# A change to a kernel

A Trainium2 kernel in Tile. Each change is traced through the code before it is run; then its result is given, and at the end why.

## The inputs

From the reference program:

~~~python
D_MODEL = 1024
BATCH = 1
SEQ = 1024
DEPTH = 1
DEC_BATCH = 8
DEC_SEQ = 16
PAST_LEN = 512
CHUNK = 64
BAND_CHUNKS = 8
WINDOW = BAND_CHUNKS * CHUNK
ATT_HEADS = 16
ATT_HEAD_DIM = 64
ATT_WIDTH = ATT_HEADS * ATT_HEAD_DIM
MAX_REL = 256
SSD_WIDTH = 2 * D_MODEL
SSD_HEAD_DIM = 64
SSD_HEADS = SSD_WIDTH // SSD_HEAD_DIM
SSD_GROUPS = 4
SSD_STATE = 128
CONV_WIDTH = 4
CONV_CH = SSD_WIDTH + 2 * SSD_GROUPS * SSD_STATE
N_BRANCH = 2
EPS = 1e-6
IN_SIZES = (ATT_WIDTH, ATT_WIDTH, ATT_WIDTH, ATT_WIDTH, SSD_WIDTH, CONV_CH, SSD_HEADS, N_BRANCH * D_MODEL)
IN_DIM = sum(IN_SIZES)
IN_SPLITS = tuple(int(v) for v in np.cumsum(IN_SIZES)[:-1])
kernel_name = "hybrid_chunkband_ssd_streaming_step"
_drawn_inputs = setup_inputs
def setup_inputs(seed: int = 0) -> dict:
    key = jax.random.key(seed)
    ks = jax.random.split(key, 32)
    f32 = jnp.float32
    rows = min(WINDOW, PAST_LEN)
    nrm = lambda k, shp, sc: jax.random.normal(k, shp, f32) * sc
    dt0 = jnp.exp(jax.random.uniform(ks[20], (DEPTH, SSD_HEADS), f32, np.log(1e-3), np.log(1e-1)))
    return {
        "x_prompt": nrm(ks[0], (BATCH, SEQ, D_MODEL), 1.0),
        "x_sample": nrm(ks[1], (DEC_BATCH, DEC_SEQ, D_MODEL), 1.0),
        "c_prompt": nrm(ks[2], (BATCH, D_MODEL), 1.0),
        "c_sample": nrm(ks[3], (DEC_BATCH, D_MODEL), 1.0),
        "cache_k": nrm(ks[4], (DEPTH, DEC_BATCH, rows, ATT_HEADS, ATT_HEAD_DIM), 1.0),
        "cache_v": nrm(ks[5], (DEPTH, DEC_BATCH, rows, ATT_HEADS, ATT_HEAD_DIM), 1.0),
        "state_conv": nrm(ks[6], (DEPTH, DEC_BATCH, CONV_WIDTH - 1, CONV_CH), 1.0),
        "state_ssm": nrm(ks[7], (DEPTH, DEC_BATCH, SSD_HEADS, SSD_HEAD_DIM, SSD_STATE), 0.5),
        "norm_g": 1.0 + nrm(ks[8], (DEPTH, D_MODEL), 0.02),
        "w_ada": nrm(ks[9], (DEPTH, D_MODEL, 3 * D_MODEL), 0.5 * D_MODEL ** -0.5),
        "b_ada": nrm(ks[10], (DEPTH, 3 * D_MODEL), 0.01),
        "w_in": nrm(ks[11], (DEPTH, D_MODEL, IN_DIM), D_MODEL ** -0.5),
        "q_norm_g": 1.0 + nrm(ks[12], (DEPTH, ATT_HEAD_DIM), 0.02),
        "k_norm_g": 1.0 + nrm(ks[13], (DEPTH, ATT_HEAD_DIM), 0.02),
        "rel_bias": nrm(ks[14], (DEPTH, ATT_HEADS, 2 * MAX_REL + 1), 0.1),
        "w_att_proj": nrm(ks[15], (DEPTH, ATT_WIDTH, D_MODEL), ATT_WIDTH ** -0.5),
        "conv_w": nrm(ks[16], (DEPTH, CONV_WIDTH, CONV_CH), CONV_WIDTH ** -0.5),
        "conv_b": nrm(ks[17], (DEPTH, CONV_CH), 0.01),
        "dt_bias": dt0 + jnp.log(-jnp.expm1(-dt0)),
        "a_log": jnp.log(jax.random.uniform(ks[18], (DEPTH, SSD_HEADS), f32, 1.0, 16.0)),
        "d_skip": 1.0 + nrm(ks[19], (DEPTH, SSD_HEADS), 0.1),
        "ssd_norm_g": 1.0 + nrm(ks[21], (DEPTH, SSD_WIDTH), 0.02),
        "w_ssd_proj": nrm(ks[22], (DEPTH, SSD_WIDTH, D_MODEL), SSD_WIDTH ** -0.5),
        "w_out": nrm(ks[23], (DEPTH, D_MODEL, D_MODEL), D_MODEL ** -0.5),
    }
def setup_inputs(seed=0):
    import zlib
    import numpy as np
    out = dict(_drawn_inputs(seed))
    spreads = {}
    factors = {'cache_k': 8.0,
     'cache_v': 7.56,
     'q_norm_g': 8.0,
     'k_norm_g': 2.81,
     'rel_bias': 8.0,
     'conv_b': 3.789,
     'd_skip': 4.985,
     'ssd_norm_g': 8.0}
    for name, (base, spread) in spreads.items():
        noise = np.random.default_rng([zlib.crc32(name.encode()), seed]).standard_normal(out[name].shape)
        drawn = base * np.exp(spread * noise) if base else spread * noise
        out[name] = __import__('jax').numpy.asarray(drawn.astype(out[name].dtype))
    for name, factor in factors.items():
        out[name] = (out[name] * factor).astype(out[name].dtype)
    return out
~~~

## The kernel

This version passes the check below. Parts that the changes do not touch are left out, as marked.

~~~python
from contextlib import ExitStack
import concourse.bass as bass
import concourse.tile as tile
from concourse import mybir
from concourse._compat import with_exitstack
F32 = mybir.dt.float32
F32R = mybir.dt.float32r
U16 = mybir.dt.uint16
F16 = mybir.dt.float16
AF = mybir.ActivationFunctionType
ALU = mybir.AluOpType
P = 128
D = 1024
KT = D // P
NP = 1024
NB = 8
NS = 16
NT = NP + NB * NS
G3 = NT // 3
NH = 16
HD = 64
NU = NH // 2
NPAIR = 16
NG = 4
PPG = NPAIR // NG
NCV = 24
HALO = 3
RW = HALO + NP + NB * (HALO + NS)
EPS = 1e-6
AHEAD = 2
GATED = (0, 1, 2, 5, 6, 9, 10, 11, 13, 14)
BIG = -1e30
TURN = 9000
COLS = 53184
QCOLS = 1024
VCOLS = 6 * 1024
RCOLS = 16 * NT + 4 * 1024 + 1280 + 32
FCOLS = COLS - RCOLS - QCOLS - VCOLS
NQ = 3 * P
NQL = NQ + 32
C_ID, C_U, C_UB, C_ONE, C_BLK, C_BM, C_SEL, C_S4, C_BM4 = 0, 128, 256, 384, 512, 640, 648, 680, 712
NCONST = 716
PARAMS = [("norm_g", KT), ("b_ada", 24), ("conv_w", NCV * 4), ("conv_b", NCV), ("qk_g", 2), ("dskip", NPAIR),
          ("ssd_g", NPAIR), ("dt_bias", 32), ("a_log", 32)]
NPAR = sum(w for _, w in PARAMS)
class NoSlot(Exception):
    pass
class Arena:
    def __init__(self, base, cols):
        self.base = base
        self.cols = cols
        self.live = {}
        self.freed = []
        self.tags = {}
        self.clock = 0
        self.now = [0.0]
    def set_layout(self, start, spec):
        slots = {}
        at = start
        for tag, n, size in spec:
            slots[tag] = []
            for _ in range(n):
                slots[tag].append((at, size))
                at += size
        assert at <= self.cols, at
        return slots
    def alloc(self, slots, tag, cols, cold=None):
        best = None
        for at, size in slots[tag]:
            assert cols <= size, (tag, cols, size)
            if any(a < at + size and at < a + s for a, s in self.live.items()):
                continue
            age = 0
            warm = False
            for a, s, t, x, w in self.freed:
                if a < at + size and at < a + s:
                    age = max(age, t)
                    warm = warm or x == cold and self.now[0] < w + 25000
            if warm:
                continue
            if best is None or age < best[0]:
                best = (age, at, size)
        if best is None:
            raise NoSlot(f"{tag}: {sorted(self.live.items())}")
        _, at, size = best
        self.live[at] = size
        self.tags[at] = tag
        return at
    def release(self, at):
        size = self.live.pop(at)
        self.clock += 1
        self.freed = [x for x in self.freed if not (at <= x[0] and x[0] + x[1] <= at + size)]
        self.freed.append((at, size, self.clock, self.tags[at], self.now[0]))
class Buf:
    def __init__(self, arena, at, cols):
        self.arena, self.at, self.cols = arena, at, cols
        v = arena.base[:, at:at + cols]
        if v.dtype == F32R:
            self.r, self.ap = v, v.bitcast(F32)
        else:
            self.ap = v
    def free(self):
        self.arena.release(self.at)
@with_exitstack
def trunk_kernel(ctx: ExitStack, tc: tile.TileContext, h):
    nc = tc.nc
    sb = ctx.enter_context(tc.tile_pool(name="sb", bufs=1))
    psd = ctx.enter_context(tc.tile_pool(name="psd", bufs=3, space=bass.MemoryType.PSUM))
    psg = ctx.enter_context(tc.tile_pool(name="psg", bufs=3, space=bass.MemoryType.PSUM))
    pss = ctx.enter_context(tc.tile_pool(name="pss", bufs=1, space=bass.MemoryType.PSUM))
    drp = ctx.enter_context(tc.tile_pool(name="drp", bufs=1, space=bass.MemoryType.DRAM))
    base = sb.tile([P, FCOLS], F32, name="arena")
    arena = Arena(base, FCOLS)
    rbase = sb.tile([P, RCOLS], F32R, name="rarena")
    rarena = Arena(rbase, RCOLS)
    class Part:
        def __init__(self, name, cols, side):
            self.name, self.cols, self.side = name, cols, side
            self.arena, self.pool = Arena(None, cols), None
        def phase(self, name, dtype):
            assert not self.arena.live
            self.close()
            with tc.using_default_side(self.side):
                self.pool = tc.tile_pool(name=f"{self.name}_{name}", bufs=1)
                self.arena.base = self.pool.__enter__().tile([P, self.cols], dtype, name=f"{self.name}a_{name}")
        def close(self):
            if self.pool is not None:
                self.pool.__exit__(None, None, None)
# ... lines 129 to 134 left out
    def nm(s):
        uid[0] += 1
        return f"{s}{uid[0]}"
    def pg(cols=512):
        return psg.tile([P, 512], F32, tag="g", name=nm("g"))[:, :cols]
    fixed = [0]
    def fix(cols):
        a = fixed[0]
        fixed[0] += cols
        return base[:, a:a + cols]
    cst = fix(NCONST)
    cpar = fix(NPAR)
    par, at = {}, 0
# ... lines 148 to 150 left out
    sel_r = rbase[:, RCOLS - 32:]
    silc = fix(KT * 32)
    modt = fix(24 * 9)
    amod = fix(KT * 9)
    cwh, cbh = par["conv_w"], par["conv_b"]
    nega = fix(32)
# ... lines 157 to 171 left out
    XW = 3 * 288 + 2 * 256
    L_RAW = arena.set_layout(fixed[0], [("raw", 2, 1024)])
    L_ATT = arena.set_layout(Z0, [("Q", 1, 16 * P), ("T", 5, NT), ("S", 10, 640), ("U", 2, 640), ("K", 4, 512), ("q", 1, 256), ("d", 1, 256),
                                  ("k", 1, 128), ("p", 1, 128), ("n", 2, 36 + 3 * 16), ("t", 6, 14)])
    L_ATT["Z"] = L_ATT["T"][2:]
    L_SSD = arena.set_layout(Z0, [("X", 1, XW), ("R", 2, 1184), ("t", 8, 36), ("pad", 1, 576), ("T", 9, NT), ("Y", 1, 1184), ("H", 1, 1024),
                                  ("g", 3, G3)])
    L_HEAD = dict(L_SSD, T=[x for x in L_SSD["T"] if x[0] + x[1] <= Z0 + 7 * NT])
    L_START = arena.set_layout(Z0, [("T", 11, NT), ("ada", 5, 1024), ("e", 2, 256)])
    L_TAIL = arena.set_layout(Z0, [("T", 15, NT)])
    L_SM = arena.set_layout(Z0 + 15 * NT, [("e", 2, 384)])
    L_H = rarena.set_layout(H0, [("h", 16, NT)])
    L_W = rarena.set_layout(W0, [("w", 4, 1024)])
    L_WA = rarena.set_layout(W0, [("w", 2, 1024)])
    L_QR = rarena.set_layout(W0 + 2 * 1024, [("q", 3, 1024)])
    L_Q = qarena.set_layout(0, [("q", 1, 1024)])
    L_ST = rarena.set_layout(W0 + 4 * 1024, [("b", 4, P), ("s", 2, P), ("x", 2, 2 * P)])
    L_W3 = varena.set_layout(0, [("w", 2, 3 * 1024)])
    L_W7 = varena.set_layout(0, [("w", 2, 7 * NQL)])
    L_QS = qarena.set_layout(0, [("ada", 1, 1024)])
    L_VA = varena.set_layout(0, [("ada", 6, 1024)])
    L_VT = varena.set_layout(0, [("T", 5, 1184)])
    v_open = [False]
    def alloc(lay, tag, cols, cold=None):
        if lay is L_Q:
            try:
                return alloc(L_QR, tag, cols)
            except NoSlot:
                pass
        if lay is L_SSD and tag == "H":
            try:
                return Buf(qarena, qarena.alloc(L_QS, "ada", cols), cols)
            except NoSlot:
                pass
        if lay is L_Q or lay is L_QS:
            return Buf(qarena, qarena.alloc(lay, tag, cols), cols)
        if lay is L_W3 or lay is L_W7 or lay is L_VT or lay is L_VA:
            return Buf(varena, varena.alloc(lay, tag, cols), cols)
        if lay is L_H or lay is L_W or lay is L_WA or lay is L_QR or lay is L_ST:
            return Buf(rarena, rarena.alloc(lay, tag, cols, cold), cols)
        if (lay is L_SSD or lay is L_HEAD or lay is L_TAIL) and tag == "T" or lay is L_HEAD and tag == "Y":
            if v_open[0]:
                try:
                    return alloc(L_VT, "T", cols)
                except NoSlot:
                    pass
        return Buf(arena, arena.alloc(lay, tag, cols), cols)
# ... lines 219 to 221 left out
    def walloc(lay, tag, cols):
        while True:
            try:
                return alloc(lay, tag, cols)
            except NoSlot as x:
                blocked[0] = str(x)
                yield None
# ... lines 229 to 250 left out
    late = tc.keep_in_program_order
    att_d = drp.tile([NU, P, NT], F32, name="att_d")
    y_d = drp.tile([NPAIR, P, NT], F32, name="y_d")
    acs_d = drp.tile([32, NT], F32, name="acs_d")
    eacs_d = drp.tile([32, NT], F32, name="eacs_d")
    gate_d = drp.tile([16, P, NT], F32, name="gate_d")
    def rsqrt_small(v):
        late(nc.gpsimd.memset(v[2], -0.5))
        nc.gpsimd.tensor_tensor(v[1], v[0], v[2], ALU.pow)
        for _ in range(2):
            nc.gpsimd.tensor_tensor(v[2], v[1], v[1], ALU.mult)
            nc.gpsimd.tensor_tensor(v[2], v[2], v[0], ALU.mult)
            nc.gpsimd.tensor_scalar(v[2], v[2], -0.5, 1.5, ALU.mult, ALU.add)
            nc.gpsimd.tensor_tensor(v[1], v[1], v[2], ALU.mult)
    jobs, parts = [], []
    wraw, wsplit = {}, {}
    loaded = [0]
    hold = [False]
    def job(*raw):
        jobs.append([len(parts) + i for i in range(len(raw))])
        parts.extend(raw)
    def w_ahead():
        while not hold[0] and loaded[0] < len(parts) and len(wraw) < 2:
            b = alloc(L_RAW, "raw", 1024)
            x = parts[loaded[0]]
            dma(b.ap[:, :x.shape[1]], x)
            wraw[loaded[0]] = b
            loaded[0] += 1
# ... lines 279 to 298 left out
        wsplit[i][2] = j + 1
        w_ahead()
    def w_split_last(i, keep):
        n = NQL
        if i not in wsplit:
            hi = alloc(L_W7, "w", 7 * n)
            wsplit[i] = [hi, alloc(L_W7, "w", 7 * n), 0]
        hi, lo, j = wsplit[i]
        if j == 3:
            row = alloc(L_WA, "w", 1024)
            wsplit[i].append(row)
        w_ahead()
        b = wraw.pop(jobs[i][j])
        pieces = [(hi.r, hi.ap, lo.r, 2 * j * n, 0, 2 * n if j < 3 else n)]
        if j == 3:
            pieces.append((row.r, row.ap, row.r[:, n:], 0, n, n))
        for h_, f_, l_, o, r, w in pieces:
            keep(nc.scalar.activation(h_[:, o:o + w], b.ap[:, r:r + w], AF.Copy))
            keep(nc.vector.tensor_tensor(l_[:, o:o + w], b.ap[:, r:r + w], f_[:, o:o + w], ALU.subtract))
        b.free()
        wsplit[i][2] = j + 1
        w_ahead()
    def w_left(i):
        return i < len(jobs) and (i not in wsplit or wsplit[i][2] < len(jobs[i]))
    def get_w(i):
        while w_left(i):
            w_split(i)
        return wsplit[i][:2]
    def w_wait(i):
        while w_left(i):
            try:
                w_split(i)
            except NoSlot as x:
                blocked[0] = str(x)
                yield None
        return wsplit[i][:2]
    def w_next(i, keep=lambda x: x):
        if w_left(i + 1):
            try:
                w_split(i + 1, keep, "q")
            except NoSlot:
                pass
    def w_done(i):
        hi, lo = wsplit.pop(i)[:2]
        if i not in handed:
            hi.free()
            lo.free()
    handed = set()
    def w_over(i, k):
        c = {3: slice(0, 512), 5: slice(512, 768), 7: slice(768, 1024)}[k]
        if k == 3:
            w_next(i)
            if i + 1 >= len(jobs) or i + 1 in wsplit or len(jobs[i]) > 1 or len(jobs[i + 1]) > 1 or jobs[i + 1][0] not in wraw:
                return
            handed.add(i)
            wsplit[i + 1] = wsplit[i][:2] + [1]
        elif i not in handed:
            return
        hi, lo, _ = wsplit[i + 1]
        b = wraw[jobs[i + 1][0]]
        nc.scalar.activation(hi.r[:, c], b.ap[:, c], AF.Copy)
        nc.vector.tensor_tensor(lo.r[:, c], b.ap[:, c], hi.ap[:, c], ALU.subtract)
        if k == 7:
            wraw.pop(jobs[i + 1][0]).free()
            w_ahead()
    widx = [0]
    att_left = [2 * NU]
    job(h["wall"][0])
    for u in range(NU - 1):
        job(*(h["wall"][1 + 4 * u + i] for i in range(3)))
        job(h["wall"][4 + 4 * u])
    job(*(h["wlast"][i] for i in range(4)))
    jobs_att = [len(jobs)]
    for x in [h["wall"][i] for i in range(29, 85)] + [h["watt"][i] for i in range(8)] + [h["wssd"][i] for i in range(16)] \
            + [h["wout"][i] for i in range(8)]:
        job(x)
    def dense(ops, evict, nk=KT, outs=1, last=False, wide=False, order=(0, 1, 2), other=False):
        i = widx[0]
        widx[0] += 1
        hi, lo = yield from w_wait(i)
        if len(jobs[min(i + 1, len(jobs) - 1)]) > 3:
            w_next(i)
        def mm(ps, o, g, k, parts=(0, 1)):
            tok = slice(g * G3, (g + 1) * G3)
            wc = slice((k * outs + o) * P, (k * outs + o + 1) * P)
            kh, kl = ops[k]
            if 0 in parts:
                nc.tensor.matmul(ps, hi.r[:, wc], kh.r[:, tok], start=k == 0, stop=False)
                nc.tensor.matmul(ps, hi.r[:, wc], kl.r[:, tok], start=False, stop=False)
            if 1 in parts:
                nc.tensor.matmul(ps, lo.r[:, wc], kh.r[:, tok], start=False, stop=k == nk - 1)
        for o in range(outs):
            if wide or (last and o == outs - 1):
                if wide or other:
                    acc = [pg(G3) for _ in range(3)]
                else:
                    acc = [psd.tile([P, G3], F32, tag="d", name=nm("d")) for _ in range(3)]
                for k in range(nk):
                    while len(ops) <= k:
                        blocked[0] = "operand"
                        yield None
                    for g in range(3):
                        mm(acc[g], o, g, k)
                        if k == nk - 1:
                            yield from evict(o, g, slice(g * G3, (g + 1) * G3), acc[g]) or ()
                        yield 3 * 162.5
                    if last and o == outs - 1:
                        for x in ops[k]:
                            x.free()
                    if k == 2 and o == 0:
                        w_next(i)
                continue
            for g in order:
                ps = psd.tile([P, G3], F32, tag="d", name=nm("d"))
                for k in range(nk):
                    while len(ops) <= k:
                        blocked[0] = "operand"
                        yield None
                    mm(ps, o, g, k)
                    if nk == KT and g == order[-1] and k in (3, 5, 7):
                        w_over(i, k)
                    yield 3 * 162.5
                yield from evict(o, g, slice(g * G3, (g + 1) * G3), ps) or ()
                if o == 0 and (g == 0 or len(jobs[min(i + 1, len(jobs) - 1)]) > 1):
                    w_next(i)
        w_done(i)
    def dense_tok(evict):
        i = widx[0]
        widx[0] += 1
        hi, lo = yield from w_wait(i)
        n = NQ if len(jobs[i]) == 3 else NQL
        for t in range(9):
            ps = pg(n) if i == 1 and t == 2 else psd.tile([P, n], F32, tag="d", name=nm("d"))
            tok = slice(t * P, (t + 1) * P)
            ks = [7, 0, 1, 2, 3, 4, 5, 6] if n == NQL and t == 8 else range(KT)
            for j, k in enumerate(ks):
                if n == NQL and k == 7:
                    row = wsplit[i][3]
                    wh, wl = row.r[:, :n], row.r[:, n:2 * n]
                else:
                    wh, wl = hi.r[:, k * n:(k + 1) * n], lo.r[:, k * n:(k + 1) * n]
                kh, kl = hops[k]
                nc.tensor.matmul(ps, kh.r[:, tok], wh, start=j == 0, stop=False)
                nc.tensor.matmul(ps, kh.r[:, tok], wl, start=False, stop=False)
                nc.tensor.matmul(ps, kl.r[:, tok], wh, start=False, stop=j == KT - 1)
                yield 3 * 173.0 * n / NQ
                if n == NQL and t == 8 and k == 7:
                    row.free()
                    w_next(i, late)
            yield from evict(t, ps)
            if t in (2, 4, 6):
                w_next(i, late)
        w_done(i)
    ct_ = alloc(L_START, "e", 256)
    dma(ct_.ap, h["cT"])
    xs_in = []
    for k in range(KT):
        b = alloc(L_START, "T", NT)
        dma(b.ap, h["xT"][k])
        xs_in.append(b)
    dma(cst, h["const"])
    dma(cpar, h["par"])
    wada = []
    def ada_load(k):
        ws = [alloc(L_VA if 2 < k < 6 else L_QS if (k, i) == (2, 1) else L_START, "ada", 1024) for i in range(2)]
        for i, w in enumerate(ws):
            dma(w.ap, h["wada1"][k][:, i * 1024:(i + 1) * 1024])
        wada.append(ws)
    ada_load(0)
    w01 = [alloc(L_W, "w", 1024) for _ in range(2)]
    wsplit[0] = w01 + [1]
    hold[0] = True
    wraw[0] = alloc(L_RAW, "raw", 1024)
    dma(wraw[0].ap, parts[0])
    loaded[0] = 1
    for k in range(1, 6):
        ada_load(k)
    nc.vector.memset(eps1, EPS)
    late(nc.scalar.activation(silc, ct_.ap, AF.Tanh, scale=0.5))
    late(nc.scalar.activation(eps2, eps1, AF.Sqrt))
    late(nc.vector.scalar_tensor_tensor(silc, silc, 1.0, ct_.ap, ALU.add, ALU.mult))
    ct_.free()
    late(nc.vector.tensor_scalar(silc, silc, 0.5, None, ALU.mult))
    hhi = [alloc(L_H, "h", NT) for _ in range(KT)]
    hlo = [alloc(L_H, "h", NT) for _ in range(KT)]
    hops = list(zip(hhi, hlo))
    m3 = modt.rearrange("p (j b) -> p j b", b=9)
    a3 = amod.rearrange("p (j b) -> p j b", b=9)
    s3 = silc.rearrange("p (j b) -> p j b", b=32)
    groups = [slice(g * G3, (g + 1) * G3) for g in range(3)]
    NO = 48
    acc = alloc(L_START, "T", NT)
    sq = [alloc(L_START, "T", NT) for _ in range(2)]
    pa = pg(9 * NO)
    pf = pg()
    late(nc.scalar.activation(acc.ap, xs_in[0].ap, AF.Square))
    FILL = {3: ((True, 384, (0, 1, 2, 3, 4, 5)),),
            4: ((False, 512, (0, 1, 2, 3)),),
            5: ((True, 512, (4, 4, 4, 5)),),
            6: ((True, 288, (0, 1, 2, 3, 4, 5)),),
            7: ((False, 384, (0, 1, 2, 3)), (False, 256, (4, 5, 4, 5)), (True, 384, (6, 7, 6, 7)))}
    fill = [alloc(L_W, "w", 1024), alloc(L_RAW, "raw", 1024)]
    f32r, f16 = fill[0].r, fill[1].ap.bitcast(F16)[:, :1024]
    late(nc.gpsimd.tensor_copy(f16, xs_in[0].ap[:, :1024]))
    late(nc.vector.tensor_copy(f32r, xs_in[0].ap[:, :1024]))
    for k in range(1, KT):
        s_ = sq[k % 2]
        for tok in groups if k == KT - 1 else (slice(0, NT),):
            late(nc.scalar.activation(s_.ap[:, tok], xs_in[k].ap[:, tok], AF.Square))
            late(nc.vector.tensor_tensor(acc.ap[:, tok], acc.ap[:, tok], s_.ap[:, tok], ALU.add))
        x = xs_in[k].ap
        if k == 2:
            late(nc.tensor.matmul(pf, x[:, :P], x[:, :512], start=True, stop=True))
        if k > 2:
            late(nc.tensor.matmul(pf[:, :64], x[:, :P], x[:, :64], start=True, stop=True))
            for half, n, where in FILL[k]:
                y = f16 if half else f32r
                for w in where:
                    late(nc.tensor.matmul(pf[:, :n], y[:, w * P:w * P + P], y[:, w * 64:w * 64 + n], start=True, stop=True))
    for j in range(9):
        late(nc.tensor.matmul(pa[:, j * NO:(j + 1) * NO], acc.ap[:, j * P:(j + 1) * P], ones[:, :NO], start=True, stop=True))
    pa = pa.rearrange("p (j c) -> p j c", c=NO)[:, :, 0]
    def mod_cols(ps, w, width, late=late):
        for k in range(KT):
            j = k % 4
            c, o = divmod(k, KT // len(w))
            o *= width
            late(nc.tensor.matmul(ps[32 * j:32 * j + 32, :], s3[:, k, :], w[c].ap[:, o:o + width], start=k < 4, stop=k >= 4,
                                  tile_position=(0, 32 * j)))
    def mod_sum(p2, me, js, late=late):
        for i, j in enumerate(js):
            late(nc.tensor.matmul(p2[:, 9 * i:9 * i + 9], me[:, i * P:(i + 1) * P], sel4, start=True, stop=True))
    def mod_bias(p2, js, late=late):
        for i, j in enumerate(js):
            late(nc.vector.tensor_scalar(m3[:, j, :], p2[:, 9 * i:9 * i + 9], par["b_ada"][:, j:j + 1], None, ALU.add))
    ms, mp, p2s = {}, {}, {}
    def mod_a(k, copy=True):
        w = wada[k]
        ps = mp[k] = pg(256)
        ms[k] = alloc(L_START, "e", 256)
        mod_cols(ps, w, 256)
        for x in w:
            x.free()
        if copy:
            mod_copy(k)
    def mod_copy(k):
        late(nc.scalar.activation(ms[k].ap, mp.pop(k), AF.Copy))
    def mod_b(k):
        p2 = p2s[k] = pg(18)
        me = ms.pop(k)
        mod_sum(p2, me.ap, (k, 8 + k))
        me.free()
    def mod_c(k):
        p2 = p2s.pop(k)
        late(nc.scalar.activation(m3[:, k, :], p2[:, :9], AF.Identity, bias=par["b_ada"][:, k:k + 1]))
        late(nc.scalar.activation(a3[:, k, :], p2[:, 9:18], AF.Identity, scale=par["norm_g"][:, k:k + 1],
                                  bias=par["b_ada"][:, 8 + k:9 + k]))
    def samples(x):
        return x.ap[:, NP:].rearrange("p (b q) -> p b q", q=NS)
    def norm_x(k):
        x = xs_in[k]
        late(nc.vector.tensor_tensor(x.ap, x.ap, rbc.ap, ALU.mult))
    ht = {}
    def h_samples(k):
        x, t = xs_in[k], alloc(L_START, "T", NT)
        ht[k] = t
        ts_ = samples(t)
        late(nc.vector.tensor_tensor(ts_, samples(x), a3[:, k, 1:].unsqueeze(2).to_broadcast([P, NB, NS]), ALU.mult))
        late(nc.vector.tensor_tensor(ts_, ts_, m3[:, k, 1:].unsqueeze(2).to_broadcast([P, NB, NS]), ALU.add))
    def h_hi(k, c):
        late(nc.scalar.activation(hhi[k].r[:, c], xs_in[k].ap[:, c], AF.Identity, scale=a3[:, k, 0:1], bias=m3[:, k, 0:1]))
    def h_rest(k):
        x, t = xs_in[k], ht[k]
        late(nc.scalar.activation(t.ap[:, :NP], x.ap[:, :NP], AF.Identity, scale=a3[:, k, 0:1], bias=m3[:, k, 0:1]))
        x.free()
    def h_smp(k):
        late(nc.scalar.activation(hhi[k].r[:, NP:], ht[k].ap[:, NP:], AF.Copy))
    def h_low(k):
        late(nc.vector.tensor_tensor(hlo[k].r, ht[k].ap, hhi[k].ap, ALU.subtract))
    first = []
    def z_mm(k, wpart, hop, gs=(0, 1, 2)):
        for g in gs:
            late(nc.tensor.matmul(first[g], w01[wpart].r[:, k * P:(k + 1) * P], hop[k].r[:, groups[g]],
                                  start=k == 0 and wpart == 0 and hop is hhi, stop=k == KT - 1 and hop is hlo))
    v = [sq[1].ap[:, i * 9:(i + 1) * 9] for i in range(4)]
    def w01_high(c):
        late(nc.scalar.activation(w01[0].r[:, c], wraw[0].ap[:, c], AF.Copy))
    def w01_low(c):
        late(nc.vector.tensor_tensor(w01[1].r[:, c], wraw[0].ap[:, c], w01[0].ap[:, c], ALU.subtract))
    late(nc.scalar.activation(v[3], pa, AF.Sqrt, scale=1.0 / D, bias=eps1))
    late(nc.vector.tensor_scalar(v[0], pa, 1.0 / D, EPS, ALU.mult, ALU.add))
    late(nc.vector.reciprocal(v[1], v[3]))
    late(nc.vector.tensor_tensor(v[2], v[1], v[1], ALU.mult))
    late(nc.vector.scalar_tensor_tensor(v[2], v[2], -0.5, v[0], ALU.mult, ALU.mult))
    late(nc.vector.scalar_tensor_tensor(v[1], v[2], 1.5, v[1], ALU.add, ALU.mult))
    late(nc.vector.scalar_tensor_tensor(par["b_ada"][:, 8:16], par["b_ada"][:, 8:16], 1.0, par["norm_g"], ALU.add, ALU.mult))
    mod_a(0)
    w01_high(slice(0, 1024))
    rbc = sq[0]
    x = xs_in[0]
    rp = [psd.tile([P, G3], F32, tag="d", name=nm("d")) for _ in range(3)]
    for g, tok in enumerate(groups):
        for j in range(3):
            late(nc.tensor.matmul(rp[g][:, j * P:(j + 1) * P], v[1][:, 3 * g + j:3 * g + j + 1].to_broadcast([P, P]), ident,
                                  start=True, stop=True))
        late(nc.vector.tensor_tensor(x.ap[:, tok], x.ap[:, tok], rp[g], ALU.mult))
        if g == 0:
            mod_b(0)
            mod_c(0)
            w01_low(slice(0, 256))
        h_hi(0, slice(tok.start, min(tok.stop, NP)))
        late(nc.scalar.activation(rbc.ap[:, tok], rp[g], AF.Copy))
    acc.free()
    sq[1].free()
    for x_ in fill:
        x_.free()
    h_samples(0)
    norm_x(1)
    h_smp(0)
    sp = pss.tile([P, 2, 512], F32, tag="s", name=nm("s"))
    first.extend([sp[:, 0, :G3], sp[:, 1, :G3], psd.tile([P, G3], F32, tag="d", name=nm("d"))])
    def w_high(j):
        late(nc.scalar.activation(wsplit[1][0].r[:, j * 1024:(j + 1) * 1024], wraw[1 + j].ap, AF.Copy))
    def w_low2(j):
        hi, lo, _ = wsplit[1]
        b = wraw.pop(1 + j)
        c = slice(j * 1024, (j + 1) * 1024)
        late(nc.vector.tensor_tensor(lo.r[:, c], b.ap, hi.ap[:, c], ALU.subtract))
        b.free()
    for k in range(KT):
        if k == 0:
            z_mm(0, 0, hhi, (0,))
            mod_a(1)
            z_mm(0, 0, hhi, (1,))
            z_mm(0, 1, hhi, (0, 1))
            z_mm(0, 0, hhi, (2,))
            z_mm(0, 1, hhi, (2,))
            mod_b(1)
            h_rest(0)
            mod_c(1)
            mod_a(2, False)
            mod_a(3, False)
            h_low(0)
            h_samples(1)
            h_hi(1, slice(0, NP))
            h_smp(1)
            mod_copy(2)
            h_rest(1)
            w01_low(slice(256, 1024))
            wraw.pop(0).free()
            z_mm(0, 0, hlo)
            mod_b(2)
            mod_c(2)
            norm_x(2)
            for i in range(3):
                if i == 1:
                    ada_load(6)
                    ada_load(7)
                b = wraw[1 + i] = alloc(L_RAW, "raw", 1024) if i < 2 else alloc(L_START, "T", 1024)
                dma(b.ap, parts[1 + i])
            loaded[0] = 4
            hold[0] = False
        else:
            if k + 1 < KT:
                h_samples(k + 1)
                h_hi(k + 1, slice(0, NP))
            if k + 2 < KT:
                mod_copy(k + 2)
            if 2 < k < 6:
                w_high(k - 3)
            if k + 1 < KT:
                h_smp(k + 1)
                h_rest(k + 1)
            h_low(k)
            z_mm(k, 0, hhi)
            z_mm(k, 1, hhi)
            if k + 3 < KT:
                mod_a(k + 3, False)
            if k + 2 < KT:
                mod_b(k + 2)
                mod_c(k + 2)
                norm_x(k + 2)
            if 2 < k < 6:
                w_low2(k - 3)
            z_mm(k, 0, hlo)
        ht.pop(k).free()
        if k == 2:
            v_phase("att", F32R)
            wsplit[1] = [alloc(L_W3, "w", 3 * 1024) for _ in range(2)] + [3]
    rbc.free()
    late(nc.scalar.activation(sel_r, sel, AF.Copy))
    late(nc.vector.tensor_scalar(par["qk_g"][:, 0:1], par["qk_g"][:, 0:1], HD ** -0.5, None, ALU.mult))
    late(nc.vector.tensor_scalar(cwh, cwh, 0.5, None, ALU.mult))
    late(nc.vector.tensor_scalar(cbh, cbh, 0.5, None, ALU.mult))
    q_phase("att", F32R)
    widx[0] = 1
    get_w(1)
    turn = alloc(L_ATT, "T", NT)
    z_first = alloc(L_ATT, "T", NT)
    turn.free()
    def ev_z(z, keep=lambda x: x):
        def ev(o, g, tok, ps):
            keep(nc.scalar.activation(z.ap[:, tok], ps, AF.Tanh, scale=0.5))
            keep(nc.vector.scalar_tensor_tensor(z.ap[:, tok], z.ap[:, tok], 1.0, ps, ALU.add, ALU.mult))
        return ev
    w_done(0)
    clock = rarena.now
    credit = [0.0]
    urgent, paced = [], []
    def ready(cond):
        while not cond():
            yield -1.0
    def until(t):
        while clock[0] < t:
            yield -1.0
    def pause(t):
        yield from until(clock[0] + t)
    def stored(*bufs):
        def wait():
            yield from pause(9000)
            for b in bufs:
                b.free()
        urgent.append(wait())
    def step(lst):
        for g in list(lst):
            try:
                c = next(g)
            except StopIteration:
                lst.remove(g)
                return True
            if c is not None and c >= 0:
                clock[0] += c
                credit[0] -= c
                return True
        return False
    def run(items):
        idle = 0
# ... lines 736 to 762 left out
    def token_sums(w32, rows, s, dst):
        ps = pg(G3)
        for g in range(3):
            nc.tensor.matmul(ps[32 * g:32 * g + 32, :], w32, s.ap[:, g * G3:(g + 1) * G3], start=True, stop=True,
                             tile_position=(0, 32 * g))
        nc.scalar.activation(s.ap[:96, :G3], ps[:96, :], AF.Copy)
        yield 1280
        for g in range(3):
            dma(dst[:, g * G3:(g + 1) * G3], s.ap[32 * g:32 * g + rows, :G3])
        s.free()
    def rsqrt_dram(d0, d1, nrow, width, b):
        n = nrow * 9
        v = [b.ap[:, i * n:(i + 1) * n] for i in range(3)]
        yield from pause(2300)
        dma(v[0], d0.rearrange("a b -> (a b)").rearrange("(p j) -> p j", p=P))
        nc.gpsimd.tensor_scalar(v[0], v[0], 1.0 / width, EPS, ALU.mult, ALU.add)
        rsqrt_small(v)
        yield from pause(6500 + 220 * n)
        dma(d1.rearrange("a b -> (a b)").rearrange("(p j) -> p j", p=P), v[1])
        b.free()
        yield from pause(2300)
    def planes(x, at, n):
        return x.ap[:, at:at + n * P].bitcast(U16).rearrange("p (t k) -> p t k", t=2)
    def words(x, at, n):
        return x.ap[:, at:at + n * P].bitcast(U16).rearrange("p (k t) -> p t k", t=2)
# ... lines 788 to 792 left out
    def ev_first():
        yield from pause(9500)
        for g in (2, 0, 1):
            yield from pause(2500)
            ev_z(z_first, late)(0, g, groups[g], first[g])
    urgent.append(ev_first())
    zs = {0: z_first}
    def attention(u):
# ... lines 801 to 803 left out
        def dense_gen():
# ... lines 805 to 810 left out
            def ev(t, ps):
# ... lines 812 to 819 left out
                if u == NU - 1:
                    nc.scalar.activation(dts["raw"].ap[:, t * 32:(t + 1) * 32], ps[:, NQ:], AF.Copy)
                nc.vector.tensor_reduce(nb.ap[:, 4 * t:4 * t + 4], s.ap.rearrange("p (h d) -> p h d", d=HD), mybir.AxisListType.X, ALU.add)
                s.free()
                st["n"] = t + 1
# ... lines 825 to 832 left out
        def prelude():
            bias = []
            for i, (t0, n) in enumerate(((0, 4), (4, 4), (8, 1))):
# ... lines 836 to 840 left out
                v = [ss] + [nb.ap[:, 36 + j * 16:36 + j * 16 + w] for j in range(2)]
                nc.gpsimd.tensor_scalar(ss, ss, 1.0 / HD, EPS, ALU.mult, ALU.add)
                rsqrt_small(v)
                o0 = 2 * (t0 % 8) * P
                x = qk.ap[:, o0:o0 + 2 * n * P].rearrange("p (h d) -> p h d", d=HD)
                nc.gpsimd.tensor_tensor(x, x, v[1].unsqueeze(2).to_broadcast([P, w, HD]), ALU.mult)
                yield from pause(2600 + 190 * w + 640 * n)
                if i == 0:
# ... lines 849 to 872 left out
                else:
# ... lines 874 to 881 left out
                    for e in range(2):
                        hs = slice(HD * e, HD * e + HD)
                        nc.scalar.activation(q4[hs, :, e, :], ps[hs, :P].rearrange("p (b s) -> p b s", s=NS), AF.Copy,
                                             scale=par["qk_g"][hs, 0:1])
# ... lines 886 to 898 left out
        def done():
            st["left"] -= 1
            att_left[0] -= 1
            if st["left"] == 0:
                dma(att_d[u], st["z"].ap)
                for n in ("z", "v"):
                    st[n].free()
        def exps(ps, sm_):
            n = len(ps)
            for e, p in enumerate(ps):
                nc.scalar.activation(p, p, AF.Exp, bias=sm_[:, 4 + e:5 + e], scale=-1.0, accum_out=sm_[:, 6 + e:7 + e])
            nc.vector.reciprocal(sm_[:, 8:8 + n], sm_[:, 6:6 + n])
            for e, p in enumerate(ps):
                nc.vector.tensor_scalar(p, p, sm_[:, 8 + e:9 + e], None, ALU.mult)
        def negated(p, least, ps, bap, most=3.0e38):
            late(nc.vector.tensor_tensor_reduce(p, ps, bap, -1.0, most, ALU.add, ALU.min, least))
        def prompt():
# ... lines 916 to 949 left out
            def weigh(js, po):
                cost = 200
                for a, j in enumerate(js):
                    n = min(j, 4) + 1
                    for i in range(n):
                        for e in range(2):
                            vc = (j + 1 - n + i) * P + e * HD
                            x, o = turned[j][e]
                            late(nc.tensor.matmul(po[e * HD:e * HD + HD, a * P:(a + 1) * P], v.ap[:, vc:vc + HD],
                                                  x.ap[:, o + i * P:o + (i + 1) * P], start=i == 0, stop=i == n - 1))
                    cost += 2 * n * 103
# ... lines 961 to 965 left out
            ROUNDS = (
# ... lines 967 to 973 left out
            for pieces, js in ROUNDS:
# ... lines 975 to 987 left out
                if pieces:
                    ps = pss.tile([P, 2, 512], F32, tag="s", name=nm("s"))
                    banks = [[ps[:, e, :] for e in range(2)], [pg() for _ in range(2)]]
                for m, c, w, k, o in pieces:
                    qs = slice(m * P, m * P + P)
                    kk = slice(max(m - 4, 0) * P + c, max(m - 4, 0) * P + c + w)
                    for i, (x, y) in enumerate(((qh, kh), (qh, kl), (ql, kh))):
                        for e in range(2):
                            hs = slice(HD * e, HD * e + HD)
                            late(nc.tensor.matmul(banks[k][e][:, o:o + w], x.r[hs, qs], y.r[hs, kk], start=i == 0, stop=i == 2))
                    cost += 3 * (max(w, 240) / 2.27 + 10)
# ... lines 999 to 1026 left out
        def sample():
# ... lines 1028 to 1032 left out
            for bg in range(2):
# ... lines 1034 to 1044 left out
                ps = pss.tile([P, 2, 512], F32, tag="s", name=nm("s"))
# ... lines 1046 to 1094 left out
                for e in range(2):
                    hs = slice(e * HD, (e + 1) * HD)
                    c = slice(NP + 64 * bg, NP + 64 * bg + 64)
                    nc.vector.scalar_tensor_tensor(
# ... lines 1099 to 1113 left out
        def ev(o, g, tok, ps):
            if g < 2:
                nc.scalar.activation(r.ap[:, HALO + g * G3:HALO + (g + 1) * G3], ps, AF.Copy)
            else:
                n = NP - 2 * G3
                nc.scalar.activation(r.ap[:, HALO + 2 * G3:HALO + NP], ps[:, :n], AF.Copy)
                nc.scalar.activation(rs[:, :, HALO:], ps[:, n:].rearrange("p (b c) -> p b c", c=NS), AF.Copy)
# ... lines 1121 to 1212 left out
    def gate_dense(**how):
        i = ngate[0]
        ngate[0] += 1
        def ev(o, g, tok, ps):
            t = yield from walloc(L_SSD, "g", G3)
            nc.scalar.activation(t.ap, ps, AF.Tanh, scale=0.5)
            store(gate_d[i][:, tok], t.ap)
            stored(t)
        yield from dense(hops, ev, **how)
    grp = {}
    def group_dense(g, lay):
        res = grp[g] = {"b": [], "c": [], "sq": None, "st": None}
        yield from conv_gen(16 + g, lay, res["b"])
        yield from conv_gen(20 + g, lay, res["c"])
    def group_lat(g):
# ... lines 1228 to 1253 left out
        res["ct"], res["tok"], res["cbm"] = ct, tok, cbm
    ssd_all = [True] + [False] * NPAIR
    def ssd(p):
        st = {}
# ... lines 1258 to 1275 left out
            def evz(o, g_, tok, ps):
                nc.scalar.activation(z.ap[:, tok], ps, AF.Tanh, scale=0.5)
                nc.vector.scalar_tensor_tensor(z.ap[:, tok], z.ap[:, tok], 1.0, ps, ALU.add, ALU.mult)
# ... lines 1279 to 1284 left out
        def prelude():
# ... lines 1286 to 1294 left out
            for e in range(2):
                dma(eb.ap[e * HD:(e + 1) * HD], eacs_d[hds[e]:hds[e] + 1].to_broadcast([HD, NT]))
            h0 = yield from walloc(lay, "H", NP)
            dma(h0.ap, h["h0"][p])
# ... lines 1299 to 1311 left out
        def main():
# ... lines 1313 to 1328 left out
            yield from pause(1800)
            v4 = lambda t: t.rearrange("p (c e d) -> p c e d", e=2, d=HD)
            for dst, sc in ((xd, d4), (xw, w4)):
                f = sc[:, :, 2 * p:2 * p + 2].unsqueeze(3).to_broadcast([P, 9, 2, HD])
                nc.vector.tensor_tensor(v4(dst.ap), v4(xw.ap), f, ALU.mult)
                yield from pause(1300)
# ... lines 1335 to 1356 left out
            def masked(q):
                t = alloc(L_ST, "x", 2 * P)
                i = 2 * (q % 2)
                nc.gpsimd.tensor_tensor(t.r.rearrange("p (b n) -> p b n", n=P), xs[q // 2].ap.unsqueeze(1).to_broadcast([P, 2, P]),
                                        bmask4[:, i:i + 2].unsqueeze(2).to_broadcast([P, 2, P]), ALU.mult)
                return t
            xm = [masked(0), masked(1)]
            yield from pause(1500)
            for j in range(2):
# ... lines 1366 to 1370 left out
                for s in range(4):
# ... lines 1372 to 1375 left out
                    for e in range(2):
                        o = c * P + e * HD
                        nc.vector.scalar_tensor_tensor(
                            hst.ap[:, o:o + HD], hst.ap[:, o - P:o - P + HD], e4[:, c, 2 * p + e:2 * p + e + 1],
                            ps[:, s * P + e * HD:s * P + e * HD + HD], ALU.mult, ALU.add)
                yield 4 * 213
                yield from pause(900)
# ... lines 1383 to 1385 left out
            sp = pss.tile([P, 2, 512], F32, tag="s", name=nm("s"))
            py = []
            for j in range(3):
                n = min(4, 9 - 4 * j)
                ps = sp[:, j, :] if j < 2 else pg()
                for s in range(n):
                    c = 4 * j + s
                    cs = slice(c * P, (c + 1) * P)
                    for e in range(2):
                        he = slice(e * HD, (e + 1) * HD)
                        nc.tensor.matmul(ps[he, s * P:(s + 1) * P], xd.ap[:, c * P + e * HD:c * P + e * HD + HD], me[e].ap[:, cs],
                                         start=True, stop=True)
                py.append(ps)
            for b in range(NB):
                for e in range(2):
                    he = slice(e * HD, (e + 1) * HD)
                    o = b * P + e * HD
                    late(nc.tensor.matmul(py[2][he, P + b * NS:P + (b + 1) * NS], h0.ap[:, o:o + HD],
                                          ct.ap[:, NP + b * NS:NP + (b + 1) * NS], start=True, stop=True))
            yield 3500
# ... lines 1406 to 1425 left out
            stored(hst)
            h4 = h0.ap.rearrange("p (b e d) -> p b e d", e=2, d=HD)
            nc.vector.scalar_tensor_tensor(x.ap, x.ap, 0.5, z.ap, ALU.mult, ALU.mult)
            yield from pause(800)
            nc.vector.tensor_tensor(h4, h4, s4[:, :, 2 * p:2 * p + 2].unsqueeze(3).to_broadcast([P, NB, 2, HD]), ALU.mult)
            yield from pause(1800)
            store(y_d[p], x.ap)
# ... lines 1433 to 1459 left out
            if p % PPG == PPG - 1:
# ... lines 1461 to 1464 left out
                r0 = drp.tile([1, NT], F32, name=nm("ya"))
                r1 = res["r"] = drp.tile([1, NT], F32, name=nm("yb"))
# ... lines 1467 to 1472 left out
    def gates_dense():
        n = 16 - len(GATED)
        for i in range(n):
            yield from gate_dense(last=i == n - 1)
    def split(t, ops):
        hi = yield from walloc(L_H, "h", NT)
        lo = yield from walloc(L_H, "h", NT)
        nc.scalar.activation(hi.r, t.ap, AF.Copy)
        yield from pause(900)
        nc.vector.tensor_tensor(lo.r, t.ap, hi.ap, ALU.subtract)
        t.free()
        ops.append((hi, lo))
    att_ops, out_ops = [], []
    ssd_ops = [[] for _ in range(NG)]
    def att_prep():
        yield from ready(lambda: ssd_all[NPAIR])
        for u in range(NU):
            t = yield from walloc(L_TAIL, "T", NT)
            dma(t.ap, att_d[u])
            yield from pause(3000)
            urgent.append(split(t, att_ops))
    def gate_loads():
        yield from ready(lambda: len(att_ops) >= NU - 1)
        for i in range(16):
            t = yield from walloc(L_TAIL, "T", NT)
            dma(t.ap, gate_d[i])
            gates.append(t)
            yield from pause(5000 if i < 2 else 10500)
# ... lines 1501 to 1517 left out
    def att_dense():
        for c in range(8):
            def ev(o, g, tok, ps, c=c):
                while len(gates) <= c:
                    blocked[0] = "gates"
                    yield None
                x = gates[c].ap[:, tok]
                nc.vector.scalar_tensor_tensor(x, x, 1.0, ps, ALU.add, ALU.mult)
            yield from dense(att_ops, ev, last=c == 7, wide=c == 0, other=True)
    def ssd_dense(g):
        for cp in range(4):
            def ev(o, g_, tok, ps, cp=cp):
                c = 2 * cp + o
                t = alloc(L_SM, "e", G3)
                nc.vector.scalar_tensor_tensor(t.ap, gates[8 + c].ap[:, tok], 1.0, ps, ALU.add, ALU.mult)
                nc.vector.tensor_tensor(gates[c].ap[:, tok], gates[c].ap[:, tok], t.ap, ALU.add)
                t.free()
                if g == NG - 1 and g_ == 2:
                    gates[8 + c].free()
                    urgent.append(split(gates[c], out_ops))
# ... lines 1538 to 1588 left out
    def head_dense():
        yield from group_dense(0, L_HEAD)
# ... lines 1591 to 1603 left out
def kernel(**inputs):
# ... lines 1605 to 1609 left out
    def lay(a):
        return np.ascontiguousarray(a)
    def kblock(w, c0, n):
        kt = w.shape[0] // P
        return w[:, c0:c0 + n].reshape(kt, P, n).transpose(1, 0, 2).reshape(P, kt * n)
    def cmaj(v):
        return v.reshape(-1, P).T
    ar = {}
    x = np.concatenate([f["x_prompt"].reshape(NP, D), f["x_sample"].reshape(NB * NS, D)], 0)
    ar["xT"] = lay(x.T.reshape(KT, P, NT))
    c = np.concatenate([f["c_prompt"], f["c_sample"]], 0)
    cp = np.zeros((P, KT, 32), f32)
    cp[:, :, :9] = c.T.reshape(KT, P, 9).transpose(1, 0, 2)
    ar["cT"] = cp.reshape(P, KT * 32)
    wa = f["w_ada"][0]
    ar["wada1"] = lay(np.stack([
        np.concatenate([wa[:, k * P:(k + 1) * P], wa[:, D + k * P:D + (k + 1) * P]], 1)
        .reshape(KT, P, 256).transpose(1, 0, 2).reshape(P, 2048) for k in range(KT)]))
    ar["wada2"] = lay(np.concatenate([kblock(wa, 2 * D + i * 512, 512).reshape(P, 4, 1024).transpose(1, 0, 2) for i in range(2)], 0))
    ar["b_ada"] = lay(cmaj(f["b_ada"][0]))
# ... lines 1630 to 1659 left out
    ar["qk_g"] = lay(np.stack([np.tile(f["q_norm_g"][0], 2), np.tile(f["k_norm_g"][0], 2)], 1))
# ... lines 1661 to 1685 left out
    ar["sconv"] = lay(sc.transpose(2, 3, 0, 1).reshape(NCV, P, NB * HALO))
    ar["dskip"] = lay(np.repeat(f["d_skip"][0], HD).reshape(NPAIR, P).T)
    ar["ssd_g"] = lay(cmaj(f["ssd_norm_g"][0]))
    ar["dt_bias"] = lay(np.tile(f["dt_bias"][0][None], (P, 1)))
    ar["a_log"] = lay(np.tile(f["a_log"][0][None], (P, 1)))
# ... lines 1691 to 1696 left out
    same = (i[:, None] // NS) == (i[None, :] // NS)
# ... lines 1698 to 1700 left out
    const[:, C_BM:C_BM + NB] = (i[:, None] // NS) == np.arange(NB)[None, :]
    const[:, C_SEL:C_SEL + 2] = (i[:, None] // HD) == np.arange(2)[None, :]
    const[:, C_S4:C_S4 + 32] = (i[:, None] % 32) == np.arange(32)[None, :]
    const[:, C_BM4:C_BM4 + 4] = (i[:, None] // NS) % 4 == np.arange(4)[None, :]
    ar["const"] = const
    ar["par"] = lay(np.concatenate([ar.pop(n) for n, _ in PARAMS], 1))
    nc = bacc.Bacc("TRN2", target_bir_lowering=False, num_devices=1)
    h, arrays = {}, {}
    for n, a in ar.items():
        arrays[f"in_{n}_dram"] = a
        h[n] = nc.dram_tensor(f"in_{n}_dram", a.shape, mybir.dt.from_np(a.dtype), kind="ExternalInput").ap()
    outs = {"out_y": (KT, P, NT), "out_k": (NU, P, 640), "out_v": (NU, P, 640), "out_conv": (NCV, P, 9 * HALO),
            "out_hp": (NPAIR, P, P), "out_hs": (NPAIR, P, NB * P)}
    for n, s in outs.items():
        h[n] = nc.dram_tensor(f"{n}_dram", s, F32, kind="ExternalOutput").ap()
# ... lines 1716 to 1722 left out
    for n in ("out_k", "out_v"):
# ... lines 1724 to 1726 left out
        t = t.reshape(D, 640)
        kv.append((lay(t[:, :512].T).reshape(1, 1, 512, NH, HD), lay(t[:, 512:].T).reshape(1, NB, NS, NH, HD)))
    co = r["out_conv_dram"].reshape(NCV, P, 9, HALO).transpose(2, 3, 0, 1).reshape(9, HALO, NCV * P)
    hp = r["out_hp_dram"].transpose(0, 2, 1)
    hs = r["out_hs_dram"].reshape(NPAIR, P, NB, P).transpose(2, 0, 3, 1)
    return (yp, ys, kv[0][0], kv[1][0], lay(co[:1]).reshape(1, 1, HALO, NCV * P), lay(hp).reshape(1, 1, 32, HD, P),
            kv[0][1], kv[1][1], lay(co[1:]).reshape(1, NB, HALO, NCV * P), lay(hs).reshape(1, NB, 32, HD, P))
~~~

## The check

Each version is built for the chip and then run in the instruction-level simulator with its race detector on. The run must end, and the outputs must be finite and agree with the reference within bounds. A version can fail by a data race, a semaphore race, a deadlock, NaN or inf, wrong values, a read of memory that it has not written, or a refusal by the build. The simulator fills memory that was never written with NaN and refuses most reads of bytes that still belong to an earlier tile. Tile gives a tile its slot at its first write; tiles of one tag take their slots in the order in which the code first writes them, while other ready work may be reordered; a deadlock over slots is found when the kernel is built.

## Change 1, to the kernel above

~~~diff
--- before.py
+++ after.py
@@ -496,7 +496,7 @@
             4: ((False, 512, (0, 1, 2, 3)),),
             5: ((True, 512, (4, 4, 4, 5)),),
             6: ((True, 288, (0, 1, 2, 3, 4, 5)),),
-            7: ((False, 384, (0, 1, 2, 3)), (False, 256, (4, 5, 4, 5)), (True, 384, (6, 7, 6, 7)))}
+            7: ((False, 256, (0, 1, 2, 3)), (True, 128, (0, 1, 2, 3, 4, 5)))}
     fill = [alloc(L_W, "w", 1024), alloc(L_RAW, "raw", 1024)]
     f32r, f16 = fill[0].r, fill[1].ap.bitcast(F16)[:, :1024]
     late(nc.gpsimd.tensor_copy(f16, xs_in[0].ap[:, :1024]))
@@ -515,6 +515,11 @@
                 y = f16 if half else f32r
                 for w in where:
                     late(nc.tensor.matmul(pf[:, :n], y[:, w * P:w * P + P], y[:, w * 64:w * 64 + n], start=True, stop=True))
+            if k == KT - 1:
+                for w in range(4):
+                    for e in range(2):
+                        late(nc.tensor.matmul(pf[e * HD:e * HD + HD, :P], f16[:, w * P + e * HD:w * P + e * HD + HD], f16[:, w * P:w * P + P],
+                                              start=True, stop=True))
     for j in range(9):
         late(nc.tensor.matmul(pa[:, j * NO:(j + 1) * NO], acc.ap[:, j * P:(j + 1) * P], ones[:, :NO], start=True, stop=True))
     pa = pa.rearrange("p (j c) -> p j c", c=NO)[:, :, 0]
~~~

### Trace

1. The hunks.
- Hunk 1: `FILL[7]` goes from three entries to two: f32r matmuls with n = 256 over w = 0..3, and f16 matmuls with n = 128 over w = 0..5. It touches `pf` (one bank of `psg`, tag "g"), `f32r` and `f16`.
- Hunk 2: at `k == KT - 1` = 7, eight added matmuls write `pf[e*64:e*64+64, :128]`, stationary `f16[:, w*128+e*64 : +64]`, moving `f16[:, w*128 : +128]`. No new tile, tag or semaphore.

2. Hunk 1, ranges. The loop reads `y[:, w * P:w * P + P]` and `y[:, w * 64:w * 64 + n]` and writes `pf[:, :n]`.
- f32r, n = 256: w = 0 reads 0:128 and 0:256; w = 2 reads 256:384 and 128:384; w = 3 reads 384:512 and 192:448.
- f16, n = 128: w = 0 reads 0:128 twice; w = 3 reads 384:512 and 192:320; w = 5 reads 640:768 and 320:448.
Does any slice pass the end? Both views hold 1024 columns, and the highest index is 767. The outputs of 256 and 128 fp32 columns lie inside the 512 of `pf = pg()`.

3. Who writes the bytes read? `tensor_copy(f16, xs_in[0].ap[:, :1024])` on GpSimd fills all 1024 f16 columns on 128 partitions, through the same F16 view that the matmuls read. `tensor_copy(f32r, xs_in[0].ap[:, :1024])` fills the f32r view. Both precede the k loop and are unchanged. Tile sets the read-after-write wait from each copy to the matmuls.

4. Hunk 2 by hand.
- w = 0, e = 0: out partitions 0:64, columns 0:128; stationary 0:64; moving 0:128.
- w = 0, e = 1: out 64:128; stationary 64:128; moving 0:128.
- w = 2, e = 1: out 64:128; stationary 320:384; moving 256:384.
- w = 3, e = 1: out 64:128; stationary 448:512; moving 384:512.
Shapes: K = 128, M = 64, N = 128, and the output [64, 128] matches. Both operands are f16 in SBUF, the output is fp32 in PSUM. Offsets are whole f16 elements.

5. Is an output at partition 64 legal without `tile_position`? The Trainium skill, "TensorE: Matmul & The Clock Gate", states that the row position follows the operands' start partition and the column position follows the output's start partition, at 0, 32, 64 or 96. Operands start at 0, outputs at 0 or 64, both allowed. The printed `weigh` and `main` write `po[e * HD:e * HD + HD, ...]` and `ps[he, ...]` without the argument too, though with fp32 operands. That page gives fast weight load only to full 128-column non-fp32 weights; a 64-column f16 weight falls outside it, which bears on speed.

6. Do the two halves collide in the bank? e = 0 writes quadrants 0 and 1, e = 1 writes quadrants 2 and 3. All use rows 0:128, so they are column tiles of one row tile. The Trainium skill, "PSUM — Partial Sum Buffer", allows different column tiles in one bank on disjoint partitions; the hazard it names is different row tiles. It also states that matmuls start and complete in program order, which orders these writes after the full-width fill matmuls in front of them.

7. Flags. Each added matmul has `start=True, stop=True`. It clears the written-bits of its own two quadrants of `pf`'s bank and overwrites. No accumulation group is open there. The next neighbour on TensorE writes `pa`, a separate live "g" tile and so another bank, also with `start=True`.

8. Slots of tag "g", three in all. `pf` is first written at k = 2 and `pa` after the loop, unchanged. `mp[0]` in `mod_a(0)` takes the third; `p2s[0]` in `mod_b(0)` needs a released one. The last access to `pf` is now the eighth added matmul, still ahead of the `pa` matmuls, so its release depends on nothing later. No cycle forms.

9. Reuse of the operands. `for x_ in fill: x_.free()` comes later in the code, so later writes to those ranges are traced after the reads and Tile orders them. The removed entries were matmuls only; the copies they waited on are already awaited at k = 3 and k = 4.

10. Values. No printed line reads `pf`; later `pg()` calls make new tiles. Inputs are unit normals, finite in f16, and sums of 128 products stay finite in fp32. The arena `clock` starts after this block and no cost is yielded here, so allocation in the generators is unchanged.

11. Weighing. No fault was found: ranges, writers, flags and slots all close. The riskiest new access is the f16 matmul into `pf[64:128, :128]`, closed by `tensor_copy(f16, ...)` for its reads and by its start partition of 64 with `start=True` for its write. The small remaining risk is a build refusal of that form. The outputs do not depend on `pf`, so the version should pass.

Verdict before the run: it passes the check (chance of passing: 93 in 100).

### Result

The version passed the check. It also gave the right result on a Trainium2 chip.

## Why change 1 passed

A near version failed with a data race:

~~~text
PsumBankConflict: PSUM bank conflict (core 0): PE WRITE(g2_114) and the earlier PE WRITE(g2_114) both use PSUM bank 3, partitions 0-31, and nothing orders them: the earlier instruction is PE instruction #76 and engine PE is only synchronized with PE instructions through #0. PSUM collision: two Tensor Engine matmuls from different row tiles (stationary operands at SBUF partitions 0 and 64, tiling mode 64x128) write the same PSUM bank quadrant (partitions 0-127 and 0-127) without ordering. The PE array runs different row tiles of one tiling mode concurrently; on trn2 this is NRT error 1004 (PSUM_COLLISION) at 4 or more fp32 columns per matmul and silently wrong sums at 1-2 columns.
[cut]
~~~

From that version to this one:

~~~diff
--- before.py
+++ after.py
@@ -520,8 +520,4 @@
                     for e in range(2):
                         late(nc.tensor.matmul(pf[e * HD:e * HD + HD, :P], f16[:, w * P + e * HD:w * P + e * HD + HD], f16[:, w * P:w * P + P],
-                                              start=True, stop=True))
-                for w in range(3):
-                    for e in range(2):
-                        late(nc.tensor.matmul(pf[:, :320], f16[e * HD:e * HD + HD, w * P:w * P + P], f16[e * HD:e * HD + HD, w * P:w * P + 320],
                                               start=True, stop=True))
     for j in range(9):
~~~

The change alters only filler matmuls into `pf`, which no printed line reads, so the risk is how they share one PSUM bank. The eight added matmuls write `pf[e * HD:e * HD + HD, :P]` and read `f16[:, ...]` on all 128 partitions: `e` moves the output partitions (0:64, 64:128) and the stationary columns, never the operands' start partition. They are column tiles of one row tile, on disjoint quadrants.

The deciding rule is in the Trainium skill, "PSUM — Partial Sum Buffer": column tiles may share a bank on disjoint partitions; different row tiles may not write one bank without synchronisation. The message agrees with it.

The near version added six more matmuls (w = 0..2, e = 0..1) with `f16[e * HD:e * HD + HD, ...]` as both operands and `pf[:, :320]` as output. There `e` moves the operands to SBUF partitions 0 and 64, the two row tiles the message names, while both write partitions 0-127 of one bank. These are the only differing lines, and no other printed matmul into `pf` has 64-row operands, so the reported pair on `g2_114` is an e = 0 and an e = 1 matmul among them. `late` gave program order only. The passing kernel's row-tiled matmuls in `prompt` write `banks[k][e]`, one bank per `e`.

The trace in hindsight. Step 6 decided it: "All use rows 0:128, so they are column tiles of one row tile", with different row tiles named as the hazard, which is the near version's fault. Its appeal to program order closes the case here, where the fill matmuls in front also start at partition 0; across row tiles of one tiling mode writing the same bank and quadrant that order is not enough. Step 5 leaned partly on fp32 precedents in `weigh` and `main`; the build and the chip run settle step 11's doubt about an f16 matmul into `pf[64:128, :128]`. Step 10's "No printed line reads `pf`" rested on printed lines only, as it said.

To carry over. When matmuls sliced by a half index are added into one PSUM tile, check which operand the index slices: output partitions (column tiles, disjoint quadrants) may share the bank, while operand partitions (row tiles) writing the same bank and quadrant collide even in program order, filler matmuls included.
